# A change to a kernel

A Trainium2 kernel in Tile. Each change is traced through the code before it is run; then its result is given, and at the end why.

## The inputs

From the reference program:

~~~python
D_MODEL = 1024
BATCH = 1
SEQ = 256
DEPTH = 2
GRID_W = 64
CTX_LEN = 256
BLOCK = 128
WINDOW = 128
ROPE_THETA = 10000.0
A_HQ = 8
A_HKV = 2
A_HD = 64
B_H = 4
B_HD = 64
B_VD = 2 * B_HD
C_HQ = 8
C_HKV = 2
C_HD = 128
N_EXPERTS = 16
N_GROUPS = 4
EXPERTS_PER_GROUP = N_EXPERTS // N_GROUPS
TOP_K = 2
D_EXPERT = 512
N_EVEN = (DEPTH + 1) // 2
N_ODD = DEPTH // 2
ALPHA = (2 * DEPTH) ** 0.25
BETA = (8 * DEPTH) ** -0.25
LN_EPS = 1e-5
QK_EPS = 1e-6
SUBLN_EPS = 1e-5
EVEN_SPLITS = (A_HQ * A_HD, A_HKV * A_HD, A_HKV * A_HD, B_H * 2 * B_HD, B_H * 2 * B_HD, B_H * B_VD)
EVEN_IN = sum(EVEN_SPLITS)
EVEN_OUT = A_HQ * A_HD + B_H * B_VD
ODD_SPLITS = (C_HQ * C_HD, C_HKV * C_HD, C_HKV * C_HD)
ODD_IN = sum(ODD_SPLITS)
ODD_OUT = C_HQ * C_HD
kernel_name = 'hybrid_diffusion_window_diff_axial_moe'
_drawn_inputs = setup_inputs
def setup_inputs(seed: int = 0) -> dict:
    key = jax.random.key(seed)
    ks = jax.random.split(key, 25)
    def nrm(k, shape, s):
        return jax.random.normal(k, shape, jnp.float32) * s
    return {
        'x': nrm(ks[0], (BATCH, SEQ, D_MODEL), 1.0),
        'c': nrm(ks[1], (BATCH, D_MODEL), 1.0),
        'ctx': nrm(ks[2], (BATCH, CTX_LEN, D_MODEL), 1.0),
        'c_ctx': nrm(ks[3], (D_MODEL,), 1.0),
        'w_mod': nrm(ks[4], (DEPTH, D_MODEL, 6 * D_MODEL), 0.5 * D_MODEL ** -0.5),
        'b_mod': nrm(ks[5], (DEPTH, 6 * D_MODEL), 0.02),
        'ln_g': 1.0 + nrm(ks[6], (DEPTH, 2, D_MODEL), 0.02),
        'ln_b': nrm(ks[7], (DEPTH, 2, D_MODEL), 0.02),
        'w_in_even': nrm(ks[8], (N_EVEN, D_MODEL, EVEN_IN), D_MODEL ** -0.5),
        'w_out_even': nrm(ks[9], (N_EVEN, EVEN_OUT, D_MODEL), BETA * EVEN_OUT ** -0.5),
        'sink_logits': nrm(ks[10], (N_EVEN, A_HQ), 0.5),
        'lam_q1': nrm(ks[11], (N_EVEN, B_HD), 0.1),
        'lam_k1': nrm(ks[12], (N_EVEN, B_HD), 0.1),
        'lam_q2': nrm(ks[13], (N_EVEN, B_HD), 0.1),
        'lam_k2': nrm(ks[14], (N_EVEN, B_HD), 0.1),
        'subln_g': 1.0 + nrm(ks[15], (N_EVEN, B_VD), 0.02),
        'w_in_odd': nrm(ks[16], (N_ODD, D_MODEL, ODD_IN), D_MODEL ** -0.5),
        'w_out_odd': nrm(ks[17], (N_ODD, ODD_OUT, D_MODEL), BETA * ODD_OUT ** -0.5),
        'q_norm_g': 1.0 + nrm(ks[18], (N_ODD, C_HD), 0.02),
        'k_norm_g': 1.0 + nrm(ks[19], (N_ODD, C_HD), 0.02),
        'w_router': nrm(ks[20], (D_MODEL, N_EXPERTS), D_MODEL ** -0.5),
        'b_router': nrm(ks[21], (N_EXPERTS,), 0.01),
        'w_gate': nrm(ks[22], (DEPTH, N_EXPERTS, D_MODEL, D_EXPERT), D_MODEL ** -0.5),
        'w_up': nrm(ks[23], (DEPTH, N_EXPERTS, D_MODEL, D_EXPERT), D_MODEL ** -0.5),
        'w_down': nrm(ks[24], (DEPTH, N_EXPERTS, D_EXPERT, D_MODEL), BETA * D_EXPERT ** -0.5),
    }
def setup_inputs(seed=0):
    import zlib
    import numpy as np
    out = dict(_drawn_inputs(seed))
    spreads = {}
    factors = {'b_mod': 3.574,
     'sink_logits': 200.0,
     'lam_q1': 5.094,
     'lam_k1': 8.0,
     'lam_q2': 8.0,
     'lam_k2': 8.0,
     'subln_g': 27.693,
     'q_norm_g': 76.123,
     'k_norm_g': 79.739,
     'b_router': 3.593}
    for name, (base, spread) in spreads.items():
        noise = np.random.default_rng([zlib.crc32(name.encode()), seed]).standard_normal(out[name].shape)
        drawn = base * np.exp(spread * noise) if base else spread * noise
        out[name] = jnp.asarray(drawn.astype(out[name].dtype))
    for name, factor in factors.items():
        out[name] = (out[name] * factor).astype(out[name].dtype)
    return out
~~~

## The kernel

This version passes the check below. Parts that the changes do not touch are left out, as marked.

~~~python
import math
import numpy as np
import concourse.bass as bass
import concourse.tile as tile
from concourse import mybir
from concourse.masks import make_identity
F32 = mybir.dt.float32
F32R = mybir.dt.float32r
BF = mybir.dt.bfloat16
I32 = mybir.dt.int32
AF = mybir.ActivationFunctionType
ALU = mybir.AluOpType
AX = mybir.AxisListType
PSUM = bass.MemoryType.PSUM
DRAM = bass.MemoryType.DRAM
IOA = bass.IndirectOffsetOnAxis
NOSYNC = mybir.DependencyInfo(mybir.DependencyClass.NoSync, mybir.DependencyReason.DATA)
P = 128
D = 1024
NE = 16
ALPHA = 4.0 ** 0.25
LAM0 = 0.2
BIG = 1.0e6
NEG = -1.0e30
FAR = 8192.0
RING = 6
# ... lines 27 to 34 stand in the diff
    {"first": 13, "static": (128, 32, 64), "sorder": (1, 0, 2),
     "dyn": (256, 160, 160, 128, 96, 64, 64, 32, 32, 32, 32, 32, 32),
     "order": (8, 9, 3, 0, 12, 5, 1, 11, 2, 4, 6, 10, 7)},
    {"first": 11, "static": (32, 32, 32), "sorder": (0, 1, 2),
     "dyn": (192, 128, 96, 64, 64, 64, 32, 32, 32, 32),
     "order": (0, 7, 9, 4, 3, 2, 1, 5, 8, 6)},
)
def ndyn(l):
    return NE - len(CAPS[l]["static"])
def cut(cap):
    out, r = [], 0
    while r < cap:
        n = 128 if cap - r >= 128 else (64 if cap - r >= 64 else 32)
        out.append((r, n))
        r += n
    return out
def const_layout():
    parts, off, start = {}, 0, []
    def add(name, a):
        nonlocal off
        a = np.ascontiguousarray(np.asarray(a, np.float32).reshape(P, -1))
        parts[name] = (len(start) - 1, off - start[-1], a)
        off += a.shape[1]
    def rope_tables(nm, hd):
        q = hd // 4
        inv = (np.float32(10000.0) ** (-np.arange(q, dtype=np.float32) / np.float32(q))).astype(np.float32)
        n = np.arange(256)
        ar = ((n // 64).astype(np.float32)[:, None] * inv).astype(np.float32)
        ac = ((n % 64).astype(np.float32)[:, None] * inv).astype(np.float32)
# ... lines 64 to 66 left out
        add(nm + "c", c.reshape(2, P, hd).transpose(1, 0, 2))
        add(nm + "s", s.reshape(2, P, hd).transpose(1, 0, 2))
    i, j = np.arange(P)[:, None], np.arange(P)[None, :]
    start.append(off)
# ... lines 71 to 74 left out
    start.append(off)
    rope_tables("r1", 128)
    start.append(off)
# ... lines 78 to 92 left out
    for R in (128, 64, 32):
        add(f"jm{R}", p[:, None] // R == np.arange(P // R)[None, :])
    for l in range(2):
        c = CAPS[l]
# ... lines 97 to 100 left out
        for r0, R in blocks_of(l):
            nj.append(np.full(P, 128 // R))
            jj.append(p // R)
# ... lines 104 to 106 left out
    start.append(off)
    return {k: (v[0], v[1], v[2].shape[1]) for k, v in parts.items()}, start, np.ascontiguousarray(arr)
def slots_of(l):
    c = CAPS[l]
# ... lines 111 to 113 left out
def blocks_of(l):
    return [b for _, _, cap in slots_of(l) for b in cut(cap)]
CL, CPART, CONST = const_layout()
SYNC = mybir.DependencyInfo(mybir.DependencyClass.Sync, mybir.DependencyReason.DATA)
class K:
    def __init__(self, tc, a):
# ... lines 120 to 124 left out
        self.rot = []
    def wdma(self, *pairs):
        for dst, src in pairs:
            i = self.nc.sync.dma_start(dst, src)
# ... lines 129 to 134 left out
    def ring_add(self, pool, n, pos=0):
        self.rot[pos:pos] = [(pool, n, f"w{pool.name}")] * n
    def ring_drop(self, pool):
        self.rot = [x for x in self.rot if x[0] is not pool]
    def wtile(self, shape):
        x = self.rot.pop(0)
        self.rot.append(x)
        pool, n, tag = x
        return pool.tile(shape, F32, name=tag, tag=tag, bufs=n)
    def wload(self, src, K, n):
        kk = 2048 // n
        ts = []
        for k in range(0, K, kk):
# ... lines 148 to 154 stand in the diff
    def phase(self, kind):
        if self.c_pp:
            self.c_pp()
        g = self.tc.tile_pool(name=f"pp{self.npp}", bufs=1, space=PSUM)
        self.npp += 1
        self.pp = g.__enter__()
        self.c_pp = lambda: g.__exit__(None, None, None)
        if kind == "attn":
            self.pmap = {"s": ("s", 2), "tr": ("tr", 2), "o": ("o", 1), "acc": ("acc", 2), "m": ("m", 1)}
        else:
            self.pmap = {"acc": ("acc", 4), "tr": ("tr", 3), "ix": ("ix", 1)} if kind == "moe0" else \
                {"acc": ("acc", 3), "tr": ("tr", 2), "ix": ("ix", 1), "c": ("c", 2)}
    def warm(self, n, role, after=None):
        nc = self.nc
        ps = self.psum([P, 512], role)
        x = self.onesb[:, None, :].to_broadcast([P, 4, P])
        for _ in range(n):
# ... lines 172 to 188 left out
    def rows(self, dst, col, n):
        nc = self.nc
        ps = self.psum([8 * n, P], "tr")
# ... lines 192 to 195 left out
        d = self.dp.tile([8 * n, P], F32, name=f"rows{self.ndr}")
# ... lines 197 to 201 left out
        ps = self.psum([8, P], "tr")
# ... lines 203 to 207 left out
        for R, v in dst.items():
# ... lines 209 to 211 left out
    def spread(self, cols, n, tag):
        pt = self.psum([8 * n, P], "tr")
        self.tr(pt, cols)
        x = self.ep.tile([8 * n, 8, P], F32, name="spr", tag=tag)
# ... lines 216 to 224 left out
    def ln_rows(self, l, i, pool, nm, tags=None):
        r = [pool.tile([P, D], F32, name=f"{nm}{j}", tag=(tags or (nm + "0", nm + "1"))[j]) for j in range(2)]
        for j, src in enumerate(("ln_g", "ln_b")):
            (self.nc.gpsimd if tags else self.nc.sync).dma_start(r[j], bass.AP(tensor=self.a[src].tensor, offset=(2 * l + i) * D, ap=[[0, P], [1, D]]))
# ... lines 229 to 236 left out
    def load(self, dst, src):
        self.nc.sync.dma_start(dst, src)
    def wload1(self, dst, src):
        self.wdma((dst, src))
# ... lines 241 to 258 left out
        ps = self.psum([P, 16], "tr")
# ... lines 260 to 273 left out
    def setup_rest(self):
# ... lines 275 to 279 left out
        for i, nm in enumerate(("ln_g", "ln_b")):
            self.load(r[32 * i:32 * i + 32], a[nm].rearrange("l i (k p) -> (l i k) p", p=P))
# ... lines 282 to 285 left out
        self.load(self.brow16, bass.AP(tensor=a["b_router"].tensor, offset=0, ap=[[0, P], [1, NE]]))
# ... lines 287 to 291 left out
    def mod_load(self, l, r, n, k0=0):
        src = self.a["w_mod"][l].rearrange("(k p) n -> p k n", p=P)
        w = [self.wload(src[:, k:k + 1, 2048 * r:2048 * r + 2048], 1, 2048) for k in range(k0, n)]
# ... lines 295 to 302 left out
    def mod_sum(self, l, r, w):
        V = self.nc.vector
        for k in range(8):
            c = self.cT[:, k, 0:1]
            for n in range(0, 2048, 1024):
                cs = slice(n, n + 1024)
                if k == 0:
                    V.tensor_scalar(w[0][:, cs], w[0][:, cs], c, None, op0=ALU.mult)
                else:
                    V.scalar_tensor_tensor(w[k][:, cs], w[k][:, cs], c, w[k - 1][:, cs], op0=ALU.mult, op1=ALU.add)
        pt = self.mod_rows(w[7:], lambda k: self.nhalf[:, 0:1].to_broadcast([P, 32]))
# ... lines 314 to 320 left out
        ps = self.psum([P, 512], "m")
# ... lines 322 to 326 left out
        pt = self.psum([P, 4, P], "m")
# ... lines 328 to 332 left out
        pt = self.mod_rows(w, lambda k: self.cT[:, k, :])
# ... lines 334 to 340 left out
    def in_cols(self, l, first):
# ... lines 342 to 344 left out
        for c in range(2):
            if first:
# ... lines 347 to 357 left out
    def split(self, hi, lo, src):
        self.nc.scalar.copy(hi, src)
        self.nc.vector.tensor_sub(lo, src, hi)
    def mm3(self, ps, xh, xl, wh, wl, first, last):
        mm = self.nc.tensor.matmul
        mm(ps, xh, wh, start=first, stop=False)
        mm(ps, xh, wl, start=False, stop=False)
        mm(ps, xl, wh, start=False, stop=last)
    def raw_T(self, dst, src, c):
        for k in range(8):
            ps = self.psum([P, 2, P], "tr")
            for t in range(2):
                self.tr(ps[:, t, :], src[:, 2 * c + t, P * k:P * k + P])
            self.nc.any.tensor_copy(dst[:, k, 256 * c:256 * c + 256], ps.rearrange("p a b -> p (a b)"))
    def affine_split(self, hh, hl, raw, s, b, c):
        nc = self.nc
        for k in range(8):
            cs = slice(256 * c, 256 * c + 256)
            r = raw[:, k, cs]
            nc.scalar.activation(hh[:, k, cs], r, AF.Identity, scale=s[:, c, k:k + 1], bias=b[:, c, k:k + 1])
# ... lines 378 to 382 left out
            nc.vector.tensor_sub(hl[:, k, cs], t, hh[:, k, cs])
    def tile_hT(self, src, t, s, b):
# ... lines 385 to 387 left out
        for g in range(2):
            ps = self.psum([P, 4, P], "tr")
            for i in range(4):
                k = 4 * g + i
                self.tr(ps[:, i, :], src[:, P * k:P * k + P])
# ... lines 393 to 397 left out
    def chunk(self, src, c0, n):
        return self.wload(src.rearrange("(k p) n -> p k n", p=P)[:, :, c0:c0 + n], 8, n)
    def split_w(self, w, n):
        kk = 2
        ts = []
        for k in range(8):
            if k % kk == 0:
                wh = self.sw.tile([P, kk, n], F32R, name="swh", tag="swh", bufs=self.nsw)
                wl = self.sw.tile([P, kk, n], F32R, name="swl", tag="swl", bufs=self.nsw)
                ts.append((wh, wl))
            self.split(wh[:, k % kk, :], wl[:, k % kk, :], w(k))
        return lambda k: [x[:, k % kk, :] for x in ts[k // kk]]
    def proj_t(self, hh, hl, tk, sw, n):
        ps = self.psum([P, n], "acc")
        for k in range(8):
            self.mm3(ps, hh[:, k, tk], hl[:, k, tk], *sw(k), k == 0, k == 7)
        return ps
    def proj_f(self, h, w, n):
        ps = self.psum([P, n], "acc")
# ... lines 417 to 434 left out
    def unit_load(self, u):
        src = self.a["w_in_even"][0].rearrange("(k p) n -> p k n", p=P)
        if u < 2:
            cs = ((256 * u, 256), (512 + 64 * u, 64), (640 + 64 * u, 64))
        else:
            cs = tuple((768 + 512 * i + 128 * (u - 2), 128) for i in range(3))
        ts = []
        for kh in range(2):
            w = self.wtile([P, 4, 384])
            o = 0
            for c, n in cs:
                self.wdma((w[:, :, o:o + n], src[:, 4 * kh:4 * kh + 4, c:c + n]))
                o += n
            ts.append(w)
        return lambda k: ts[k // 4][:, k % 4, :]
    def unit_proj(self, u, h, sw=None):
# ... lines 451 to 459 left out
        for t in range(4):
            ps = self.proj_t(*h, slice(P * t, P * t + P), sw, 384)
# ... lines 462 to 466 left out
            if A:
                nc.any.tensor_copy(z[:, 320:384], z[:, 256:320])
# ... lines 469 to 472 left out
            nc.any.tensor_copy(qk[:, :, P * t:P * t + P], pt)
        return qk, v
    def attn_load(self):
        a, ap = self.a, self.ap
        self.sink = ap.tile([P, 8], F32, name="sink")
        self.load(self.sink, bass.AP(tensor=a["sink_logits"].tensor, offset=0, ap=[[0, P], [1, 8]]))
        self.lq = self.wk.tile([P, 4, 64], F32, name="lq", tag="rp2", bufs=1)
        for i, nm in enumerate(("lam_q1", "lam_k1", "lam_q2", "lam_k2")):
            self.load(self.lq[:, i], bass.AP(tensor=a[nm].tensor, offset=0, ap=[[0, P], [1, 64]]))
# ... lines 482 to 499 left out
    def attn_a(self, part, g, qk, v, oT):
        nc, wk, sm = self.nc, self.wk, self.sm
        mk = self.mk
        k0, nk = (0, 512) if part == 0 else (256, 256)
        nkt = nk // P
        for i in range(2):
            pr = 2 * g + i
            nsk = self.nsk[:, 2 * pr:2 * pr + 2]
            for tt in range(2):
                t = 2 * part + tt
                pss = []
                st = sm.tile([P, 5, 2], F32, name="st", tag="st")
                for sd in range(2):
                    sl = slice(64 * sd, 64 * sd + 64)
                    ps = self.psum([P, nk], "s")
                    nc.tensor.matmul(ps, qk[sl, i, P * t:P * t + P], qk[sl, 2, k0:k0 + nk], start=True, stop=part == 1)
# ... lines 516 to 518 left out
                    pss.append(ps)
# ... lines 520 to 523 left out
                for sd in range(2):
                    p = wk.tile([P, nk], F32, name="pe", tag="pe", bufs=3)
                    nc.scalar.activation(p, pss[sd], AF.Exp, bias=st[:, 1, sd:sd + 1], scale=0.125,
                                         accum_out=st[:, 4, sd:sd + 1])
                    ex.append(p)
# ... lines 529 to 532 left out
                PT = []
                for sd in range(2):
# ... lines 535 to 539 left out
                    nc.any.tensor_copy(x, pt)
                    PT.append(x)
                po = self.psum([P, P], "o")
                for k in range(nkt):
                    for sd in range(2):
                        nc.tensor.matmul(po[64 * sd:64 * sd + 64, :], v[:, k0 // P + k, :], PT[sd][:, k, :],
                                         start=k == 0, stop=k == nkt - 1, tile_position=(0, 64 * sd), skip_group_check=True)
                nc.any.tensor_copy(oT[:, pr, P * t:P * t + P], po)
    def attn_b(self, part, h, qk, v, oT):
        nc, wk, sm = self.nc, self.wk, self.sm
        k0, nk = (0, 512) if part == 0 else (256, 256)
# ... lines 551 to 553 left out
        for tt in range(2):
# ... lines 555 to 557 left out
            for m in range(2):
                sl = slice(64 * m, 64 * m + 64)
                ps = self.psum([P, nk], "s")
                nc.tensor.matmul(ps, qk[sl, 0, P * t:P * t + P], qk[sl, 1, k0:k0 + nk], start=True, stop=True)
# ... lines 562 to 566 left out
                ex.append(p)
# ... lines 568 to 574 left out
            aT = wk.tile([P, nkt, P], F32, name="aT", tag="PT", bufs=4)
            nc.any.tensor_copy(aT, pt)
            po = self.psum([P, P], "o")
            for k in range(nkt):
                nc.tensor.matmul(po, aT[:, k, :], v[:, k0 // P + k, :], start=k == 0, stop=k == nkt - 1)
# ... lines 580 to 583 left out
            os_.append(ob)
        nc.vector.tensor_scalar(st[:, :, 6], st[:, :, 5], 1.0 / 128.0, None, op0=ALU.mult)
        self.rstd(st[:, :, 7], st[:, :, 6], 2, 1e-5)
        pt = self.psum([P, 2, P], "tr")
# ... lines 588 to 592 left out
    def odd_setup(self):
# ... lines 594 to 596 left out
        for i, nm in enumerate(("q_norm_g", "k_norm_g")):
            self.load(gq[:, i], bass.AP(tensor=a[nm].tensor, offset=0, ap=[[0, P], [1, P]]))
# ... lines 599 to 610 left out
    def odd(self, get_h, oT, pre):
# ... lines 612 to 620 left out
        def kv_tile(t):
# ... lines 622 to 642 left out
            nc.any.tensor_copy(kT[:, :, P * t:P * t + P], pt)
        for t in (2, 3, 0, 1):
            kv_tile(t)
        for c in range(2):
            wq = pre[1 + c]
            for t in range(2):
# ... lines 649 to 659 left out
                nc.any.tensor_copy(qT[:, 4 * c:4 * c + 4, P * t:P * t + P], pt)
        for h in range(8):
            kv = h // 4
            PT = wk.tile([P, 4, 256], F32, name="PT", tag="big", bufs=2)
            for t in range(2):
# ... lines 665 to 676 left out
                nc.any.tensor_copy(PT[:, :, P * t:P * t + P], pt)
# ... lines 678 to 680 left out
            nc.any.tensor_copy(oT[:, h, 0:256], po)
    def norm(self, z, act=False):
# ... lines 683 to 686 left out
        mv = sm.tile([P, 4], F32, name="mv", tag="mv")
        nc.vector.bn_aggr(mv[:, 0:2], bs)
        self.rstd(mv[:, 2:3], mv[:, 1:2], 1, 1e-5)
        if act:
            nc.vector.scalar_tensor_tensor(mv[:, 3:4], mv[:, 0:1], -1.0, mv[:, 2:3], op0=ALU.mult, op1=ALU.mult)
            nc.scalar.activation(z, z, AF.Identity, scale=mv[:, 2:3], bias=mv[:, 3:4])
        else:
            nc.vector.tensor_scalar(z, z, mv[:, 0:1], mv[:, 2:3], op0=ALU.subtract, op1=ALU.mult)
    def out_load(self, l):
        src = (self.a["w_out_even"], self.a["w_out_odd"])[l][0]
        src = src.rearrange("(k p) n -> p k n", p=P)
        return [self.wload(src[:, :, 512 * n:512 * n + 512], 8, 512) for n in range(2)]
    def out_proj(self, l, ts, w, oT, rows, h2d, score):
        nc, wk = self.nc, self.wkb
        for n, t in [(n, t) for n in range(2) for t in ts]:
            c = t // 2
            g1, G2, B2 = [rows[:, 3 * c + i] for i in range(3)]
            cs = slice(512 * n, 512 * n + 512)
            zs = []
            if n:
                zs.append(self.half_T(self.xs[:, t, 0:512], 0))
# ... lines 708 to 713 left out
            nc.vector.tensor_mul(y, ps, g1[:, cs])
            nc.vector.scalar_tensor_tensor(self.xs[:, t, cs], self.xs[:, t, cs], ALPHA if l == 0 else 1.0, y,
# ... lines 716 to 718 left out
            last = t == ts[-1]
            if last:
                w0 = self.warm(7, "m", mm.ins.name)
            zs.append(self.half_T(self.xs[:, t, 512:1024], 1))
            nc.vector.bn_stats(bs[:, 1], self.xs[:, t, 512:1024])
            wg, bl = self.router
            pr = self.psum([P, P], "tr")
            for k in range(8):
                j = k % 4
                nc.tensor.matmul(pr[32 * j:32 * j + 32, :], wg[:, c, k, :], zs[k // 4][:, j, :], start=k < 4, stop=k > 3,
                                 tile_position=(0, 32 * j), skip_group_check=True)
            lp = wk.tile([P, P], F32, name="lp", tag="lp", bufs=1)
            nc.scalar.copy(lp, pr)
            ps = self.psum([P, NE], "tr")
            self.routed = nc.tensor.matmul(ps, lp, self.const("sum4"), start=True, stop=True).ins.name
            mv = self.sm.tile([P, 6], F32, name="mv5", tag="mv5")
            nc.vector.bn_aggr(mv[:, 0:2], bs)
            self.rstd(mv[:, 2:3], mv[:, 1:2], 1, 1e-5)
# ... lines 737 to 748 stand in the diff
                nc.scalar.copy(self.h2s[0][:, t], h2)
                nc.vector.tensor_sub(self.h2s[1][:, t], h2, self.h2s[0][:, t])
            nc.vector.tensor_scalar(sc, sc, 1.0, None, op0=ALU.add)
            nc.vector.reciprocal(sc, sc)
            nc.vector.tensor_mul(mv[:, 4:5], mv[:, 3:4], mv[:, 2:3])
            nc.scalar.activation(z, z, AF.Identity, scale=mv[:, 2:3], bias=mv[:, 4:5])
            if last:
                i = nc.scalar.activation(self.junk, self.nhalf[:, 0:1], AF.Sigmoid)
                self.tc.add_manual_dep(i.ins, e.ins.name, NOSYNC, reason="behind the exponentials")
    def half_T(self, x, h):
        zT = self.wkb.tile([P, 4, P], F32, name="zT", tag=f"zT{h}", bufs=1)
        pt = self.psum([P, 4, P], "tr")
# ... lines 761 to 764 left out
    def mid_rows(self, l, n, pool):
# ... lines 766 to 771 left out
        self.rows(r, G, 3 * n)
        wg = pool.tile([P, n, 8, 32], F32, name=f"wg{l}")
# ... lines 774 to 776 left out
        self.nc.gpsimd.memset(wg, 0.0)
        for c in range(n):
            for i in range(2):
                x = wg[:, c, :, 0:NE] if i else self.wk0.tile([P, 8, NE], F32, name="wb", tag="cr", bufs=2)
                V.tensor_tensor(x, self.wr, G[:, 3 * c + 2 - i][:, :, None].to_broadcast([P, 8, NE]), op=ALU.mult)
                V.tensor_reduce(sb[:, c, i], x.rearrange("p k e -> p e k"), axis=AX.X, op=ALU.add)
        ps = self.psum([P, n * 2 * NE], "tr")
        self.nc.tensor.matmul(ps, self.nhalf[:, 0:1].to_broadcast([P, P]), sb.rearrange("p c i e -> p (c i e)"), start=True, stop=True)
        V.tensor_scalar(bl.rearrange("p c i e -> p (c i e)"), ps, -2.0, None, op0=ALU.mult)
        self.router = wg, bl
        return r
    def route_a(self, l, T, s, rp):
# ... lines 789 to 792 left out
        def t_(name, *shape, dt=F32):
            return rp.tile([P] + list(shape), dt, name=name)
# ... lines 795 to 838 left out
        st = CAPS[l]["first"]
# ... lines 840 to 844 left out
    def second(self, dst, o, T):
        hi = self.const("tok0", 4, 4)[:, 0:T, 2:3]
        self.nc.vector.scalar_tensor_tensor(dst, o, float(P * T), hi.to_broadcast(list(o.shape)), op0=ALU.mult, op1=ALU.add)
    def pieces(self, dst, src, tmp):
        V = self.nc.vector
        V.tensor_copy(dst(0), src)
        V.tensor_tensor(tmp, src, dst(0), op=ALU.subtract)
        V.tensor_copy(dst(1), tmp)
        V.tensor_tensor(tmp, tmp, dst(1), op=ALU.subtract)
        V.tensor_copy(dst(2), tmp)
    def gates(self, l, T, rp):
# ... lines 856 to 858 left out
        def t_(name, *shape, dt=F32):
            return rp.tile([P] + list(shape), dt, name=name)
# ... lines 861 to 868 left out
        gate = self.gp.tile([P, T, 2], F32, name=f"gate{l}")
        TT(gate, g, m1.to_broadcast([P, T, 2]), op=ALU.mult)
        if l == 0:
            self.gate = gate
            return
        gE = t_("gE", T, NE)
        TT(gE, o[0], gate[:, :, 0:1].to_broadcast([P, T, NE]), op=ALU.mult)
        TT(tmp, o[1], gate[:, :, 1:2].to_broadcast([P, T, NE]), op=ALU.mult)
# ... lines 877 to 879 left out
        st = CAPS[l]["first"]
        RH = self.rt["RH"]
        self.pieces(lambda i: RH[:, :, 0:NS, 1 + 2 * i], gE[:, :, st:st + NS], tmp[:, :, 0:NS])
    def route_b(self, l, T, rp):
# ... lines 884 to 888 left out
        st = CAPS[l]["first"]
        def t_(name, *shape, dt=F32):
            return rp.tile([P] + list(shape), dt, name=name)
# ... lines 892 to 933 left out
    def route_c(self, l, T, rp):
# ... lines 935 to 937 left out
        st = CAPS[l]["first"]
        PM, cnt, big = [self.rt[k] for k in ("PM", "cnt", "big")]
        def t_(name, *shape, dt=F32):
            return rp.tile([P] + list(shape), dt, name=name)
        cap = t_("cap", NE)
        capD = t_("capD", ND)
        V.tensor_copy(cap[:, st:st + NS], self.const(f"scap{l}"))
        TT(big, PM.rearrange("p s e -> p e s"), self.const(f"dcap{l}")[:, None, :].to_broadcast([P, ND, ND]), op=ALU.mult)
        V.tensor_reduce(capD, big, axis=AX.X, op=ALU.add)
        if st:
            V.tensor_copy(cap[:, 0:st], capD[:, 0:st])
        if st < ND:
            V.tensor_copy(cap[:, st + NS:NE], capD[:, st:ND])
        ov = t_("ov", NE)
        TT(ov, cnt[:, 0], cap, op=ALU.subtract)
# ... lines 953 to 957 left out
        self.rt.update(cap=cap, ov=ov)
    def block_index(self, l, T, slots, b, ixs):
# ... lines 960 to 962 left out
        n = sum(len(cut(cap)) for _, _, cap in slots)
        pi = self.psum([P, n, 2], "ix")
        j = 0
        for kind, i, cap in slots:
            sc = i if kind == "s" else NE - ndyn(l) + i
            for r0, R in cut(cap):
# ... lines 969 to 976 left out
        self.finish_index(l, x, y, pi, *([self.const(f"{nm}{l}")[:, b:b + n] for nm in ("nj", "jj")] if l == 0 else (None, None)))
# ... lines 978 to 990 left out
        if nj is None:
            V.tensor_scalar(y, pi[:, :, 1], FAR, None, op0=ALU.add)
            return
        w = self.sm.tile([P, pi.shape[1]], F32, name="ix", tag="ix", bufs=2)
        V.scalar_tensor_tensor(w, pi[:, :, 1], FAR, nj, op0=ALU.add, op1=ALU.mult)
        self.mark = V.tensor_tensor(y, w, jj, op=ALU.add).ins.name
    def expert_load(self, l, kind, i):
        nc, a = self.nc, self.a
        out = []
        if kind == "d":
# ... lines 1001 to 1012 stand in the diff
    def scatter(self, y, si, R, yd, NT):
# ... lines 1014 to 1038 stand in the diff
            nc.vector.tensor_mul(sg, sg, pu)
# ... lines 1040 to 1046 stand in the diff
        ps = self.psum([P, W])
        for k in range(8):
            for j in range(2 * q):
                src = gate(k) if j < q else up(k)
                jj = j % q
                nc.tensor.matmul(ps[R * j:R * j + R, :], xt[:, k, :], src[:, W * jj:W * jj + W],
                                 start=k == 0, stop=k == 7, tile_position=(0, R * j), skip_group_check=True)
        gu = ep.tile([P, W], F32, name="gu", tag="gu")
        nc.any.tensor_copy(gu, ps)
        n = W // P
        pt = self.psum([P, n, 2, q, R], "tr")
        for i in range(n):
            self.tr(pt[:, i].rearrange("p a b c -> p (a b c)"), gu[:, P * i:P * i + P])
        sg = ep.tile([P, n, q, R], F32, name="sgs", tag="sg")
        nc.scalar.activation(sg, pt[:, :, 0], AF.Sigmoid)
        nc.vector.tensor_mul(sg, sg, pt[:, :, 0])
        nc.vector.tensor_mul(aT.rearrange("p (b i) r -> p i b r", b=q), sg, pt[:, :, 1])
        return aT
    def down(self, aT, R, w, out):
# ... lines 1066 to 1072 stand in the diff
                    nc.tensor.matmul(ps, aT[:, k, :], w(k)[:, 512 * n:512 * n + 512], start=k == 0, stop=k == 3)
                out(ps, slice(512 * n, 512 * n + 512))
        else:
            ps = self.psum([P, W])
            for k in range(4):
                for j in range(nj):
                    nc.tensor.matmul(ps[R * j:R * j + R, :], aT[:, k, :], w(k)[:, W * j:W * j + W],
                                     start=k == 0, stop=k == 3, tile_position=(0, R * j), skip_group_check=True)
            out(ps, slice(0, W))
    def rows_out(self, R):
        y = self.ep.tile([P, D * R // P], F32, name="y", tag="y")
        return y, lambda ps, cs: self.nc.any.tensor_copy(y[:, cs], ps)
    def pick(self, dd, T):
        nc = self.nc
        R = dd.shape[2]
        xt = self.ep.tile([P, 8, R], F32, name="xt", tag="xt")
        kb = min(8, 512 // R)
        for k0 in range(0, 8, kb):
            n = min(kb, 8 - k0)
            pt = self.psum([P, n, R], "tr")
            for k in range(n):
                ks = slice(P * (k0 + k), P * (k0 + k) + P)
                for t in range(T):
                    for i in range(2):
                        nc.tensor.matmul(pt[:, k, :], self.h2s[i][:, t, ks], dd[:, t, :],
                                         start=t == 0 and i == 0, stop=t == T - 1 and i == 1)
            nc.any.tensor_copy(xt[:, k0:k0 + n, :], pt)
        return xt
    def put_out(self, R, gate):
        nc, ep = self.nc, self.ep
        W = D * R // P
        yh = ep.tile([P, W], F32R, name="yh", tag="yh")
        yl = ep.tile([P, W], F32R, name="yl", tag="yl")
        def out(ps, cs):
            n = cs.stop - cs.start
            t = ep.tile([P, n], F32, name="yt", tag="yt")
            nc.vector.scalar_tensor_tensor(t, ps, gate, self.rg[R][:, cs], op0=ALU.mult, op1=ALU.mult)
            nc.scalar.copy(yh[:, cs], t)
            nc.vector.tensor_sub(yl[:, cs], t, yh[:, cs])
# ... lines 1112 to 1130 left out
    def moe(self, l, T, h2d, yd, rp, prep):
        nc = self.nc
        NT = P * T
        slots = slots_of(l)
        nb = len(blocks_of(l))
        ixs = [self.gp.tile([P, nb], I32 if l == 0 else F32, name=f"ix{i}{l}") for i in range(2)]
        b = [0]
        def onehots(blks):
            n = sum(R for _, _, R in blks)
            dd = self.sp.tile([P, T, n], F32R, name="ddr", tag="ddr", bufs=2)
            o = 0
            for sc, r0, R in blks:
                nc.vector.tensor_tensor(dd[:, :, o:o + R], self.const("iota")[:, r0:r0 + R][:, None, :].to_broadcast([P, T, R]),
                                        self.rt["Rs"][:, :, sc:sc + 1].to_broadcast([P, T, R]), op=ALU.is_equal)
                o += R
            return dd
        def run(part):
# ... lines 1148 to 1162 stand in the diff
            out, n = [], 0
            for kind, i, cap in part:
                sc = i if kind == "s" else NE - ndyn(l) + i
                for j, (r0, R) in enumerate(cut(cap)):
                    if not out or n + R > P:
                        out.append([])
                        n = 0
                    out[-1].append((sc, r0, R, (kind, i) if j == 0 else None))
                    n += R
            return out
        todo, held = [], []
        def run1(grs, xt0=None, last=False):
            for g in grs:
                xt, xt0 = xt0 or self.pick(onehots([x[:3] for x in g]), T), None
                while todo:
                    step()
                o = 0
                for sc, r0, R, load in g:
                    todo.append((xt[:, :, o:o + R], R, load))
                    o += R
            while last and todo:
# ... lines 1184 to 1186 left out
        def step():
            xt, R, load = todo.pop(0)
            if load:
                self.w1 = early.pop(0) if early else self.expert_load(l, *load)
            wg, wu, wd = self.w1
            aT = self.hidden(xt, R, wg, wu)
# ... lines 1193 to 1196 left out
            self.down(aT, R, wd, out)
            held.append((y, R, x))
        def flush():
            while held:
                self.put(*held.pop(0), T)
        NS = NE - ndyn(l)
        early = [self.expert_load(l, *s[:2]) for s in slots[:NS]] if l else []
# ... lines 1204 to 1214 left out
        for lo, hi in ((NS, NS + 3), (NS + 3, NS + 8), (NS + 8, len(slots))):
            n = self.block_index(l, T, slots[lo:hi], n, ixs)
        if l:
            self.route_c(l, T, rp)
            while len(todo) > KEEP:
# ... lines 1220 to 1226 left out
    def overflow_prep(self, l, T):
# ... lines 1228 to 1231 left out
        for b in range(T):
            for t in range(T):
                nc.vector.scalar_tensor_tensor(ro[:, :, b, t], rt["rk"][:, t, :], -128.0 * b, rt["cap"], op0=ALU.add, op1=ALU.subtract)
# ... lines 1235 to 1244 left out
    def overflow(self, l, T, h2d, yd, prep):
# ... lines 1246 to 1252 left out
        with tc.If(v > 0):
# ... lines 1254 to 1256 left out
            with tc.For_i(0, NE, 1) as e, tc.tile_pool(name=f"ov{l}", bufs=2) as vp:
                fl = vp.tile([1, T], I32, name="fl")
                nc.sync.dma_start(fl, fid[bass.ds(e, 1)])
                for b in range(T):
                    fv = nc.values_load(fl[0:1, b:b + 1], min_val=0, max_val=512)
                    with tc.If(fv > 0):
                        rs = vp.tile([P, T, T], F32, name="rs")
                        nc.sync.dma_start(rs.rearrange("p b t -> p (b t)"), rod[bass.ds(e, 1)].rearrange("o p x -> (o p) x"))
                        kk = vp.tile([P, T], F32, name="kk")
                        nc.sync.dma_start(kk, k2d[bass.ds(e, 1)].rearrange("o p t -> (o p) t"))
                        rh = vp.tile([P, T, 4 + 2 * l], BF, name="rh")
                        nc.vector.tensor_copy(rh, tok)
                        if l == 0:
                            self.second(rh[:, :, 3:4], kk[:, :, None], T)
                        else:
                            k3 = vp.tile([P, T], F32, name="k3")
                            self.pieces(lambda i: rh[:, :, 1 + 2 * i], kk, k3)
# ... lines 1274 to 1279 left out
                        if l == 0:
                            self.finish_index(l, *ix, pi, None, None)
                            xg = vp.tile([P, D], F32, name="xg", bufs=1)
                            nc.vector.memset(xg, 0.0)
                            self.gather(xg, ix[0], P, h2d, NT)
                            xt = self.xgT(xg, P)
                        else:
                            self.finish_index(l, *ix, pi, None, None)
                            ddr = self.sp.tile([P, T, P], F32R, name="ddr", tag="ddr", bufs=2)
                            nc.vector.tensor_tensor(ddr, *eq, op=ALU.is_equal)
                            xt = self.pick(ddr, T)
# ... lines 1291 to 1297 stand in the diff
                                return w
                            return get
                        aT = self.hidden(xt, P, part("w_gate"), part("w_up"))
                        wd = part("w_down")
                        y, out = self.rows_out(P) if l == 0 else self.put_out(P, ix[1])
                        pss = [self.psum([P, 512]) for _ in range(2)]
                        for k in range(4):
                            w = wd(k)
                            for n in range(2):
                                nc.tensor.matmul(pss[n], aT[:, k, :], w[:, 512 * n:512 * n + 512], start=k == 0, stop=k == 3)
                        for n in range(2):
                            out(pss[n], slice(512 * n, 512 * n + 512))
# ... lines 1310 to 1319 left out
    def combine(self, t, y, rg2):
        nc = self.nc
        dg = self.wk.tile([P, 2, P], F32, name="dg", tag="kn", bufs=1)
        for k in range(2):
            nc.vector.tensor_scalar(dg[:, k], self.ident, self.gate[:, t, k:k + 1], None, op0=ALU.mult)
        for n in range(2):
            cs = slice(512 * n, 512 * n + 512)
            ps = self.psum([P, 512], "s")
            for k in range(2):
                i = nc.tensor.matmul(ps, dg[:, k], y[:, k, cs], start=k == 0, stop=k == 1)
                self.tc.add_manual_dep(i.ins, self.w0, NOSYNC, reason="behind the pause")
            nc.vector.tensor_mul(y[:, 0, cs], ps, rg2[:, t // 2, cs])
            nc.vector.tensor_add(self.xs[:, t, cs], self.xs[:, t, cs], y[:, 0, cs])
# ... lines 1333 to 1341 left out
    def even(self, h, oT, c_h, right, u0):
# ... lines 1343 to 1361 left out
        right()
# ... lines 1363 to 1366 left out
    def run(self):
        tc, nc, a = self.tc, self.nc, self.a
        def pool(name, bufs=1, side="left", **kw):
            g = tc.tile_pool(name=name, bufs=bufs, side=side, **kw)
            return g.__enter__(), lambda: g.__exit__(None, None, None)
        self.cp, c_cp = pool("cp")
        self.sm, c_sm = pool("sm", 4)
        self.wk0, c_wk0 = pool("wk0", 1)
        ring, c_ring = pool("ring")
        self.ring_add(ring, RING)
# ... lines 1377 to 1385 left out
        xsp, c_xs = pool("xs", side="right")
# ... lines 1387 to 1389 left out
        for l in range(2):
# ... lines 1391 to 1393 left out
            op, c_op = pool(f"op{l}", side="right")
            self.hp, c_hp = pool(f"hp{l}", side="right")
            if l == 0:
                self.sw, c_sw = pool(f"sw{l}", side="right")
# ... lines 1398 to 1405 left out
            def right():
                mp, c_mp = pool(f"mp{l}", side="right")
                self.wkb, c_wkb = pool(f"wk{l}b", 2, side="right")
# ... lines 1409 to 1411 left out
            if l == 0:
# ... lines 1413 to 1430 left out
                w = self.even(h, oT, c_h, right, u0)
                ts = (0, 1, 2, 3)
            else:
# ... lines 1434 to 1450 left out
                mp = right()
                self.scale_rows(2, self.ln_rows(0, 1, mp, "lnA"), ALPHA)
                ts = (0, 1)
            if l == 0:
# ... lines 1455 to 1457 left out
                self.ring_add(ring2, RING2, 2)
            ring3, c_ring3 = pool(f"ring3{l}") if RING3[l] else (None, lambda: None)
            if RING3[l]:
                self.ring_add(ring3, RING3[l], 2 + RING2)
            if l == 1:
                h2p, c_h2 = pool("h2p")
                self.h2s = [h2p.tile([P, 2, D], F32R, name=f"h2s{i}") for i in range(2)]
            self.out_proj(l, ts, w, oT, self.mid, self.h2d, self.score)
            rp, c_rp = pool(f"rp{l}")
            for c in cl:
# ... lines 1468 to 1479 stand in the diff
                xp, c_xp = pool(f"xp{l}", side="right")
                self.xg = [xp.tile([P, D], F32, name=f"xg{i}") for i in range(3)]
                for x in self.xg:
                    nc.gpsimd.memset(x, 0.0)
            else:
                self.rg = {R: fp.tile([P, D * R // P], F32, name=f"rg{R}") for R in (128, 64, 32)}
            def prep():
                r = self.ln_rows(l, 0, self.ep, "lnB", ("xt", "y") if l == 0 else ("yh", "yl"))
                if l:
                    G = self.wk0.tile([P, 1, 8], F32, name="G", tag="Gc")
                    nc.vector.tensor_copy(G[:, 0], self.mvec(l, 0, 5))
                    self.rows_cut(self.rg, G)
                return lambda mark: self.scale_rows(T, r, ALPHA, mark)
            self.moe(l, T, self.h2d, yd, rp, prep)
            if l == 0:
                G = self.wk0.tile([P, 2, 8], F32, name="G", tag="Gc")
                for c in range(2):
                    nc.vector.tensor_copy(G[:, c], self.mvec(0, c, 5))
# ... lines 1498 to 1505 stand in the diff
            if l == 0:
                w_in = a["w_in_odd"][0]
                pre = [self.chunk(w_in, 1024, 512)]
                c_xp()
            prep = self.overflow_prep(l, T)
            self.overflow(l, T, self.h2d, yd, prep)
            c_rp()
            c_ring3()
            if l == 1:
# ... lines 1515 to 1520 stand in the diff
            self.norm(self.xs[:, t, :], True)
        self.scale_rows(2, r, 1.0)
        for t in range(2):
            nc.sync.dma_start(a["out"][0][P * t:P * t + P, :], self.xs[:, t, :])
        c_wk()
        c_fp()
        c_xs()
        for c in (self.c_pp, c_ring2, c_dp, c_gp, c_ring, c_wk0, c_sm, c_cp):
            c()
_INS = ['x', 'c', 'ctx', 'c_ctx', 'w_mod', 'b_mod', 'ln_g', 'ln_b', 'w_in_even', 'w_out_even', 'sink_logits',
        'lam_q1', 'lam_k1', 'lam_q2', 'lam_k2', 'subln_g', 'w_in_odd', 'w_out_odd', 'q_norm_g', 'k_norm_g',
        'w_router', 'b_router', 'w_gate', 'w_up', 'w_down']
_OUT = (1, 256, 1024)
def build(tc, *args):
    K(tc, dict(zip(_INS + ["cst", "out"], args))).run()
def kernel(**inputs):
# ... lines 1537 to 1540 left out
    for name in _INS + ["cst"]:
        a = CONST if name == "cst" else np.ascontiguousarray(inputs[name])
        arrays[f"in_{name}_dram"] = a
        args.append(nc.dram_tensor(f"in_{name}_dram", a.shape, mybir.dt.from_np(a.dtype), kind="ExternalInput").ap())
    args.append(nc.dram_tensor("out_0_dram", _OUT, F32, kind="ExternalOutput").ap())
# ... lines 1546 to 1549 left out
~~~

## The check

Each version is built for the chip and then run in the instruction-level simulator with its race detector on. The run must end, and the outputs must be finite and agree with the reference within bounds. A version can fail by a data race, a semaphore race, a deadlock, NaN or inf, wrong values, a read of memory that it has not written, or a refusal by the build. The simulator fills memory that was never written with NaN and refuses most reads of bytes that still belong to an earlier tile. Tile gives a tile its slot at its first write; tiles of one tag take their slots in the order in which the code first writes them, while other ready work may be reordered; a deadlock over slots is found when the kernel is built. The race detector takes semaphore waits and drains, with what follows from them, as order. Queue order serves between TensorE's matmuls and transposes, except in the row-tile case below; on another engine it does not order a compute instruction's write after an earlier compute instruction's read, whatever the distance. It also counts as data races, when nothing orders them, two engines on one PSUM bank and 32-partition quadrant, reads included; two matmuls from different row tiles of one tiling mode into one bank and quadrant; and two Pool instructions in which different Q7 cores both read or both write the same 16 partitions, the cores being counted from each operand's start partition. A wait on an engine's compute instruction covers its earlier compute instructions. Most reads of SBUF or PSUM bytes last written under another tensor's name are refused, padding included.

## Change 1, to the kernel above

~~~diff
--- before.py
+++ after.py
@@ -27,8 +27,8 @@
 RING2 = 6
 MODV = ((1, 1), (1, 2))
 MODS = {1: (0, 1), 2: (0, 2), 3: (1, 0), 4: (1, 1), 5: (1, 2)}
-RING3 = (2, 0)
-RING4 = 2
+RING3 = (1, 0)
+HI = 3
 HOLD = 1
 KEEP = 1
 CAPS = (
@@ -148,7 +148,10 @@
             w = self.wtile([P, kk, n])
             self.wdma((w, src[:, k:k + kk, :]))
             ts.append(w)
-        return lambda k: ts[k // kk][:, k % kk, :]
+        def get(k):
+            return ts[k // kk][:, k % kk, :]
+        get.tile = lambda k: (ts[k // kk], k % kk)
+        return get
     def psum(self, shape, role="acc", dt=F32):
         tag, bufs = self.pmap[role]
         return self.pp.tile(shape, dt, name=tag, tag=tag, bufs=bufs)
@@ -737,12 +740,15 @@
             nc.vector.tensor_scalar(mv[:, 3:4], mv[:, 0:1], -1.0, None, op0=ALU.mult)
             z = self.xs[:, t, :]
             h2 = wk.tile([P, D], F32, name="h2", tag="h2")
-            nc.vector.scalar_tensor_tensor(h2, z, mv[:, 0:1], G2, op0=ALU.subtract, op1=ALU.mult)
+            hq, rq = "p (k q) -> p q k", "p (q k) -> p q k"
+            nc.vector.scalar_tensor_tensor(h2.rearrange(hq, k=8), z.rearrange(rq, k=8), mv[:, 0:1], G2.rearrange(rq, k=8),
+                                           op0=ALU.subtract, op1=ALU.mult)
             sc = score[:, t, :]
             nc.vector.scalar_tensor_tensor(sc, bl[:, c, 1], mv[:, 3:4], ps, op0=ALU.mult, op1=ALU.add)
             nc.vector.scalar_tensor_tensor(sc, sc, mv[:, 2:3], bl[:, c, 0], op0=ALU.mult, op1=ALU.add)
             e = nc.scalar.activation(sc, sc, AF.Exp, scale=-1.0)
-            nc.vector.scalar_tensor_tensor(h2, h2, mv[:, 2:3], B2, op0=ALU.mult, op1=ALU.add)
+            nc.vector.scalar_tensor_tensor(h2.rearrange(hq, k=8), h2.rearrange(hq, k=8), mv[:, 2:3], B2.rearrange(rq, k=8),
+                                           op0=ALU.mult, op1=ALU.add)
             if l == 0:
                 nc.scalar.dma_start(h2d[P * t:P * t + P, :], h2)
             else:
@@ -1001,12 +1007,27 @@
             v = nc.sync.value_load(self.ids[0:1, i:i + 1], min_val=0, max_val=NE - 1)
         for nm in ("w_gate", "w_up", "w_down"):
             K = 4 if nm == "w_down" else 8
+            rows = "(k p)" if nm == "w_down" else "(p k)"
             if kind == "s":
-                src = a[nm][l][CAPS[l]["first"] + i].rearrange("(k p) f -> p k f", p=P)
+                src = a[nm][l][CAPS[l]["first"] + i].rearrange(f"{rows} f -> p k f", p=P)
             else:
-                src = a[nm][l][bass.ds(v, 1)].rearrange("o (k p) f -> p (o k) f", p=P)
+                src = a[nm][l][bass.ds(v, 1)].rearrange(f"o {rows} f -> p (o k) f", p=P)
             out.append(self.wload(src, K, 4096 // K))
         return out
+    def halves(self, w, K):
+        n = 4096 // K
+        kk = 1024 // n
+        done = {}
+        def get(k):
+            if k not in done:
+                k0 = k - k % kk
+                hi, lo = [self.hi.tile([P, kk, n], F32R, name=x, tag=x) for x in ("hi", "lo")]
+                t, j0 = w.tile(k0)
+                self.split(hi, lo, t[:, j0:j0 + kk])
+                for j in range(kk):
+                    done[k0 + j] = [hi[:, j], lo[:, j]]
+            return done[k]
+        return get
     def gather(self, xg, gi, R, h2d, NT):
         return self.nc.gpsimd.indirect_dma_start(out=xg[:R, :], out_offset=None, in_=h2d[:, :], in_offset=IOA(ap=gi[:R, :], axis=0),
                                           bounds_check=NT - 1, oob_is_err=False)
@@ -1014,25 +1035,35 @@
         nj = P // R
         self.nc.gpsimd.indirect_dma_start(out=yd.rearrange("r (j w) -> (r j) w", j=nj), out_offset=IOA(ap=si, axis=0),
                                           in_=y, in_offset=None, bounds_check=2 * NT * nj - 1, oob_is_err=False)
-    def xgT(self, xg, R):
-        nc = self.nc
-        xt = self.ep.tile([P, 8, R], F32, name="xt", tag="xt")
+    def pair(self, K, nm):
+        return [self.ep.tile([P, K, P], F32R, name=f"{nm}{i}", tag=nm) for i in range(2)]
+    def take(self, x, ks, pt):
+        if isinstance(x, list):
+            self.split(x[0][:, ks], x[1][:, ks], pt)
+        else:
+            self.nc.any.tensor_copy(x[:, ks], pt)
+    def xgT(self, xg, R, two=False):
+        nc = self.nc
+        xt = self.pair(8, "xt") if two else self.ep.tile([P, 8, R], F32, name="xt", tag="xt")
         kb = min(8, 512 // R)
         for k0 in range(0, 8, kb):
             pt = self.psum([P, kb, R], "tr")
             for k in range(kb):
                 self.tr(pt[:, k, :], xg[:R, P * (k0 + k):P * (k0 + k) + P], R)
-            nc.any.tensor_copy(xt[:, k0:k0 + kb, :], pt)
+            self.take(xt, slice(k0, k0 + kb), pt)
         return xt
     def hidden(self, xt, R, gate, up):
         nc, ep = self.nc, self.ep
-        aT = ep.tile([P, 4, R], F32, name="aT", tag="aT")
+        two = isinstance(xt, list)
+        aT = self.pair(4, "aT") if two else ep.tile([P, 4, R], F32, name="aT", tag="aT")
         if R == 128:
             pg, pu = self.psum([P, 512]), self.psum([P, 512])
-            for k in range(8):
-                nc.tensor.matmul(pg, xt[:, k, :], gate(k), start=k == 0, stop=k == 7)
-            for k in range(8):
-                nc.tensor.matmul(pu, xt[:, k, :], up(k), start=k == 0, stop=k == 7)
+            for ps, w in ((pg, gate), (pu, up)):
+                for k in range(8):
+                    if two:
+                        self.mm3(ps, xt[0][:, k, :], xt[1][:, k, :], *w(k), k == 0, k == 7)
+                    else:
+                        nc.tensor.matmul(ps, xt[:, k, :], w(k), start=k == 0, stop=k == 7)
             sg = ep.tile([P, 512], F32, name="sg", tag="sg")
             nc.scalar.activation(sg, pg, AF.Sigmoid)
             nc.vector.tensor_mul(sg, sg, pg)
@@ -1040,7 +1071,7 @@
             pt = self.psum([P, 4, P], "tr")
             for k in range(4):
                 self.tr(pt[:, k, :], sg[:, P * k:P * k + P])
-            nc.any.tensor_copy(aT, pt)
+            self.take(aT, slice(0, 4), pt)
             return aT
         W = 8 * R
         q = 512 // W
@@ -1066,7 +1097,15 @@
         nc = self.nc
         nj = P // R
         W = D // nj
-        if R == 128:
+        if isinstance(aT, list):
+            pss = [self.psum([P, 512]) for _ in range(2)]
+            css = [slice(512 * n, 512 * n + 512) for n in range(2)]
+            for k in range(4):
+                for ps, cs in zip(pss, css):
+                    self.mm3(ps, aT[0][:, k, :], aT[1][:, k, :], *[x[:, cs] for x in w(k)], k == 0, k == 3)
+            for ps, cs in zip(pss, css):
+                out(ps, cs)
+        elif R == 128:
             for n in range(2):
                 ps = self.psum([P, 512])
                 for k in range(4):
@@ -1148,15 +1187,20 @@
             for kind, i, cap in part:
                 wg, wu, wd = self.expert_load(l, kind, i)
                 for r0, R in cut(cap):
+                    two = R == P
+                    if two:
+                        ws = [self.halves(w, k) for w, k in ((wg, 8), (wu, 8), (wd, 4))]
+                    else:
+                        ws = wg, wu, wd
                     x, z = [v[:, b[0]:b[0] + 1] for v in ixs]
                     xg = self.xg[b[0] % len(self.xg)]
                     g = self.gather(xg, x, R, h2d, NT)
                     if b[0] == HOLD:
                         self.hold = g.ins.name
-                    xt = self.xgT(xg, R)
+                    xt = self.xgT(xg, R, two)
                     y, out = self.rows_out(R)
-                    aT = self.hidden(xt, R, wg, wu)
-                    self.down(aT, R, wd, out)
+                    aT = self.hidden(xt, R, *ws[:2])
+                    self.down(aT, R, ws[2], out)
                     self.scatter(y, z, R, yd, NT)
                     b[0] += 1
         def groups(part):
@@ -1291,7 +1335,8 @@
                         def part(nm):
                             kp = 4 if nm == "w_down" else 8
                             n = 4096 // kp
-                            s = a[nm][l][bass.ds(e, 1)].rearrange("o (k p) f -> p (o k) f", p=P)
+                            rows = "(k p)" if nm == "w_down" else "(p k)"
+                            s = a[nm][l][bass.ds(e, 1)].rearrange(f"o {rows} f -> p (o k) f", p=P)
                             def get(k):
                                 w = self.ep.tile([P, n], F32, name="wv" + nm, tag="xt" if kp == 4 else "gu")
                                 nc.sync.dma_start(w, s[:, k, :])
@@ -1468,12 +1513,10 @@
                 c()
             if c_fp:
                 c_fp()
-            if l == 0:
-                ring4, c_ring4 = pool("ring4")
-                self.ring_add(ring4, RING4, len(self.rot))
             self.fp, c_fp = pool(f"fp{l}", side="right")
             fp = self.fp
             self.phase(f"moe{l}")
+            self.hi, c_hi = pool(f"hi{l}", HI, side="right") if l == 0 else (None, lambda: None)
             self.sp, c_sp = pool(f"sp{l}", 2, side="right")
             self.ep, c_ep = pool(f"ep{l}", 2, side="right")
             if l == 0:
@@ -1498,8 +1541,6 @@
                 x = self.spread(G.rearrange("p a k -> p (a k)"), 2, "y")
             self.ring_drop(ring3)
             if l == 0:
-                self.ring_drop(ring4)
-                c_ring4()
                 rg2 = self.wtile([P, 2, D])
                 for c in range(2):
                     self.spread_rows(x, c, rg2[:, c])
@@ -1515,6 +1556,7 @@
                 c_h2()
             c_ep()
             c_sp()
+            c_hi()
         self.wk, c_wk = pool("wkc", 2)
         r = self.ln_rows(1, 1, self.wk, "lnC")
         for t in range(2):
~~~

### Trace

1. Hunks, in order.
 - Constants: `RING3` goes from (2, 0) to (1, 0), `RING4` goes, `HI = 3` comes.
 - `wload` returns `get` with an attribute `get.tile`.
 - `out_proj`: h2 is written through permuted views.
 - `expert_load`: gate and up rows are split "(p k)", down stays "(k p)". New `halves` uses tags "hi" and "lo".
 - New `pair` and `take`; `xgT` and `hidden` can work on pairs (tags "xt", "aT").
 - `down`: list branch with two "acc" banks and `mm3`.
 - `run`: `two = R == P` picks the split path.
 - Overflow `part`: the same row split.
 - `run()`: ring4 is removed, pool hi0 opens on the right before sp and closes after it.

2. Is the permutation consistent? `h2.rearrange("p (k q) -> p q k", k=8)` puts element (q,k) at column 128k+q. `z.rearrange("p (q k) -> p q k", k=8)` reads column 8q+k. So h2[128k+q] = f(z[8q+k]). For q=0, k=0..7, z columns 0..7 go to h2 columns 0,128,...,896; for q=127, k=7, z 1023 goes to 1023. `G2` and `B2` use the same view as z, so each gain meets its own feature. The second instruction reads and writes h2 through one identical view, so no element is overwritten before its own read. All operands are [128,128,8]; the inner step of 128 elements fits the 16-bit step the Trainium skill describes, and partitions stay in dim 0.

3. Who reads h2? `h2d` (layer 0) goes through gather and `xgT`, whose slice 128k..128k+127 holds features 8q+k on partition q. Weights "(p k) f -> p k f" put row 8p+k at partition p, slot k, so they match. Layer 1 reads `h2s` through `pick` with `ks` at P*k: the same features, and the same `expert_load`. The overflow `part` is also changed for "w_gate" and "w_up". The down projection contracts over the hidden dimension, which is not permuted, and stays "(k p)". The router uses `zs`, transposed from xs, not h2. All consumers agree.

4. Does "o (p k) f -> p (o k) f" form a legal access? The o dimension has size 1 from `bass.ds(v, 1)`; k now has step 512 and count 8. A merge of a size-one dimension with k is mathematically fine, although o's stride no longer equals 8 times k's stride as before. Whether the rearrange checks this cannot be read from these lines; no fault can be rested on it. The source of one `wdma`, slots k..k+3, is 2048 contiguous floats per partition, and its destination is [P,4,512].

5. `halves`, by hand. Gate: K=8, n=512, kk=2. `get(0)` asks `w.tile(0)`: wload's own kk is 2048/512=4, giving (ts[0], 0), and `t[:, 0:2]` is [P,2,512]. `get(2)` gives (ts[0],2); `get(4)` gives (ts[1],0); `get(6)` gives (ts[1],2). Down: K=4, n=1024, kk=1, wload kk=2: k=3 gives (ts[1],1), shape [P,1,1024]. Every hi and lo is 4096 bytes per partition. `done` makes the second call in `down` reuse the same tiles. `split` writes hi wholly on ScalarE, then lo on VectorE reading t and hi: written before read, with both SBUF inputs starting in quadrant 0.

6. Can the hi/lo slots deadlock? There are three slots per tag. Order is gate 0,2,4,6, up 0,2,4,6, down 0..3. Matmuls consume in that order: each pair ends after its two k values, or after both column halves in `down`. At most one pair must be live for progress, so the fourth first write waits only for earlier matmuls. The 256 cap makes two blocks; the raw ring tiles stay live and are split afresh for the second block. A cap of 160 is 128+32: the second block takes raw `wg, wu, wd`, still callable. No cycle.

7. Tags "xt" and "aT" in ep have 2 bufs; `pair` takes both slots. `x[0]` and `x[1]` of a block are first written by `take` at k0=0, then filled at k0=4, and released by the gate and up matmuls. The next block's x waits for those, which need nothing from it. The same holds for aT. A remaining owner of "xt" in layer 0 is `ln_rows(..., ("xt","y"))` from `prep`. Could it hold a slot while a pair needs two? Its release is `scale_rows`, which acts on xs with rows and a mark; `self.mark` is set by index work and `self.hold` is a gather, neither of which needs an xt slot of its own block. The lines calling `prep` are left out, so this is not closed fully, but no cycle appears in what is printed. In overflow xt is single, as `two` defaults to False; "wv" down tiles follow it in "xt".

8. `take` on PSUM: ScalarE copies pt to x[0], VectorE then subtracts x[0] from the same pt. Both read one bank, which the Trainium skill names a collision if simultaneous. The subtract's input hi is the copy's output, so it waits for the copy. VectorE has one PSUM input only. The next "tr" owner waits for both readers. Closed by `self.nc.vector.tensor_sub(lo, src, hi)`.

9. `down` list branch: pg, pu and the two pss fill "acc"'s 4 banks; `[P,512]` is one bank each. The two groups interleave in different banks, each with start only at k==0's first mm3 matmul and stop at k==3's last, so no `first_mm` clears the other's bits. pg and pu are read before aT exists. pss of the next block wait on `out` copies. No loop.

10. Operands of `mm3`: all F32R, on both sides, as in `proj_t`; `x[:, cs]` of hi[:, 0] is [P,512], contiguous. The unsplit path keeps F32 with F32. Dropping the low-by-low product costs a term far below the kept ones, so values stay close to fp32; layer 1 routing sees only such rounding.

11. Space. Removed: ring4 2*8192 plus one ring3 tile 8192 = 24576 bytes. Added: 2 tags * 3 * 4096 = 24576. The expert phase is thus unchanged, and xt/aT slots keep 4096 and 2048 bytes. In overflow ring4 had been closed before, so that phase is 16384 higher than it was, yet `c_xp` has freed 3*4096 = 12288 against the expert phase; the vp pool's printed tiles are one 4096-byte xg and small ones. Lines 1274-1279 are left out, but the visible sum is well below 12288.

12. Pools: right order is fp, hi, sp, ep, xp; closing is xp, ep, sp, hi, with fp later. Left: ring3 then rp, closed rp then ring3. For l=1 `c_hi` is an empty lambda. Nothing printed still names `ring4`. Ring depth is 6+6+1=13, and one expert needs 2+2+2=6 tiles, so double loading still fits.

13. Weighing. The riskiest new access is the permuted feature order across h2, gate and up; it closes because both `expert_load` and the overflow `part` use "(p k)". Next are the paired slots in "xt" against `prep`'s rows, and the size-one merge in the rearrange; neither shows a fault. The forecast is that the version passes.

Verdict before the run: it passes the check (chance of passing: 80 in 100).

### Result

The version passed the check. It also gave the right result on a Trainium2 chip.

## Why change 1 passed

A near version deadlocked:

~~~text
DeadlockException: Deadlock detected!
Tile G_7354 (needed by I-7355, InstTensorCopy from kernel.py::774) is waiting for a slot of tag 'Gc' of pool 'wk0' (bufs=1); all of that tag's slots are held by G_5873.
Tile hi_4456 (needed by I-4457, InstTensorCopy from kernel.py::362) is waiting for a slot of tag 'hi' (without tag= or offset=, a tile's tag is its name) of pool 'hi0' (bufs=4); all of that tag's slots are held by hi_4420, hi_4429, hi_4438, hi_4447.
[cut]
~~~

From that version to this one (the hunks that bear on the fault; 2 others are left out):

~~~diff
--- before.py
+++ after.py
@@ -28,6 +28,6 @@
 MODV = ((1, 1), (1, 2))
 MODS = {1: (0, 1), 2: (0, 2), 3: (1, 0), 4: (1, 1), 5: (1, 2)}
-RING3 = (2, 0)
-HI = 4
+RING3 = (1, 0)
+HI = 3
 HOLD = 1
 KEEP = 1
@@ -1022,9 +1022,7 @@
             if k not in done:
                 k0 = k - k % kk
-                hi = self.hi.tile([P, kk, n], F32R, name="hi", tag="hi")
+                hi, lo = [self.hi.tile([P, kk, n], F32R, name=x, tag=x) for x in ("hi", "lo")]
                 t, j0 = w.tile(k0)
-                x = t[:, j0:j0 + kk]
-                lo = x.bitcast(F32R)
-                self.split(hi, lo, x)
+                self.split(hi, lo, t[:, j0:j0 + kk])
                 for j in range(kk):
                     done[k0 + j] = [hi[:, j], lo[:, j]]
@@ -1100,13 +1098,17 @@
         nj = P // R
         W = D // nj
-        if R == 128:
+        if isinstance(aT, list):
+            pss = [self.psum([P, 512]) for _ in range(2)]
+            css = [slice(512 * n, 512 * n + 512) for n in range(2)]
+            for k in range(4):
+                for ps, cs in zip(pss, css):
+                    self.mm3(ps, aT[0][:, k, :], aT[1][:, k, :], *[x[:, cs] for x in w(k)], k == 0, k == 3)
+            for ps, cs in zip(pss, css):
+                out(ps, cs)
+        elif R == 128:
             for n in range(2):
                 ps = self.psum([P, 512])
                 for k in range(4):
-                    cs = slice(512 * n, 512 * n + 512)
-                    if isinstance(aT, list):
-                        self.mm3(ps, aT[0][:, k, :], aT[1][:, k, :], *[x[:, cs] for x in w(k)], k == 0, k == 3)
-                    else:
-                        nc.tensor.matmul(ps, aT[:, k, :], w(k)[:, cs], start=k == 0, stop=k == 3)
+                    nc.tensor.matmul(ps, aT[:, k, :], w(k)[:, 512 * n:512 * n + 512], start=k == 0, stop=k == 3)
                 out(ps, slice(512 * n, 512 * n + 512))
         else:
@@ -1184,8 +1186,11 @@
         def run(part):
             for kind, i, cap in part:
-                ws = wg, wu, wd = self.expert_load(l, kind, i)
+                wg, wu, wd = self.expert_load(l, kind, i)
                 for r0, R in cut(cap):
-                    if R == P and ws:
-                        (wg, wu, wd), ws = [self.halves(w, k) for w, k in zip(ws, (8, 8, 4))], None
+                    two = R == P
+                    if two:
+                        ws = [self.halves(w, k) for w, k in ((wg, 8), (wu, 8), (wd, 4))]
+                    else:
+                        ws = wg, wu, wd
                     x, z = [v[:, b[0]:b[0] + 1] for v in ixs]
                     xg = self.xg[b[0] % len(self.xg)]
~~~

The place most at risk is the life of the split weights across blocks of one expert.

In the near version `(wg, wu, wd), ws = [...], None` made `halves` once per expert, and `done` kept its tiles for every block. Layer 0 has a cap of 256, two blocks of 128. Gate fills four hi tiles (k = 0, 2, 4, 6) and the second block reads them again. The first up tile needs a fifth slot. The second block's `xt` pair needs both "xt" slots, which the first block's up matmuls hold: a cycle.

The message fits: hi_4420, 4429, 4438, 4447 lie nine ids apart (tile, copy, subtract, six matmuls), and hi_4456 follows at the same step, so the holders are gate and the waiter is up. That cap 256 is the expert is likely; the message does not name it. The Gc line has later ids and is likely a consequence.

Here `ws = [self.halves(w, k) ...]` stands inside the block loop, so each tile is released within its block. Splitting again needs intact weights: `lo` is now its own tile, not `x.bitcast(F32R)`. With `HI = 3`, `down` also keeps k outermost; n outermost would, in the order written, leave four hi tiles still to be read (not run).

The rule, that a slot returns only after its tile's last access, here a matmul's read, fits the message and code.

The trace in hindsight. Step 6 decided it: "The 256 cap makes two blocks; the raw ring tiles stay live and are split afresh for the second block." Step 9 saw the k-major order only as a bank question; that it also ends the use of each hi tile before the next k, in the order written, is covered by step 6's remark on both column halves.



Recounted: 24576 bytes removed and added, 13 ring tiles, 6 per expert, 4096 per hi tile. Step 13 ranks the feature order as the riskiest place, whereas the near run shows it was the hi slots.

Steps 7 and 11 rested partly on left-out lines (the `prep` call, the overflow tiles), and step 4 on unseen builder behaviour. The pass settles all three for the build.

To carry over. When a change caches derived tiles in a pool with few slots, count the tiles still to be read by the next block of the same expert; if they fill the tag and the current block needs one more slot before the next block can read them, the build deadlocks.
